# A change to a kernel

A Trainium2 kernel in Tile for eight cores. Each change is traced through the code before it is run; then its result is given, and at the end why.

## The inputs

From the reference program:

~~~python
D_MODEL = 1024
BATCH = 1
SEQ = 128
DEPTH = 1
DEC_BATCH = 1
DEC_SEQ = 512
PAST_LEN = 128
GRID_W = 64
N_HEADS = 6
HEAD_DIM = 64
V_DIM = 2 * HEAD_DIM
ATTN_QK_WIDTH = N_HEADS * 2 * HEAD_DIM
ATTN_V_WIDTH = N_HEADS * V_DIM
N_FOURIER_GROUPS = 4
FOURIER_GROUP_DIM = 64
FOURIER_WIDTH = N_FOURIER_GROUPS * FOURIER_GROUP_DIM
IN_WIDTH = 2 * ATTN_QK_WIDTH + ATTN_V_WIDTH + FOURIER_WIDTH + 2 * D_MODEL
N_EXPERTS = 16
CAPACITY_FACTOR = 2
D_FF = 2816
ROPE_THETA = 10000.0
Q_BLOCK = 128
EPS = 1e-6
SUBLN_EPS = 1e-5
N_MOD = 6
kernel_name = 'hybrid_diffusion_diffattn_fnet_ec'
_drawn_inputs = setup_float32
def setup_float32(seed: int = 0) -> dict:
    key = jax.random.key(0)
    ks = jax.random.split(key, 32)
    f32 = jnp.float32
    nrm = lambda k, shape, s: jax.random.normal(k, shape, f32) * s
    return {
        'x_prompt': nrm(ks[0], (BATCH, SEQ, D_MODEL), 1.0),
        'x_sample': nrm(ks[1], (DEC_BATCH, DEC_SEQ, D_MODEL), 1.0),
        'c': nrm(ks[2], (DEC_BATCH, D_MODEL), 1.0),
        'cache_k': nrm(ks[3], (DEC_BATCH, DEPTH, N_HEADS, PAST_LEN, 2 * HEAD_DIM), 1.0),
        'cache_v': nrm(ks[4], (DEC_BATCH, DEPTH, N_HEADS, PAST_LEN, V_DIM), 1.0),
        'c_ctx': nrm(ks[5], (D_MODEL,), 1.0),
        'w_mod': nrm(ks[6], (DEPTH, D_MODEL, N_MOD * D_MODEL), 0.5 * D_MODEL ** -0.5),
        'b_mod': nrm(ks[7], (DEPTH, N_MOD * D_MODEL), 0.02),
        'g_pre_mix': 1.0 + nrm(ks[8], (DEPTH, D_MODEL), 0.02),
        'g_post_mix': 1.0 + nrm(ks[9], (DEPTH, D_MODEL), 0.02),
        'g_pre_ffn': 1.0 + nrm(ks[10], (DEPTH, D_MODEL), 0.02),
        'g_post_ffn': 1.0 + nrm(ks[11], (DEPTH, D_MODEL), 0.02),
        'w_in': nrm(ks[12], (DEPTH, D_MODEL, IN_WIDTH), D_MODEL ** -0.5),
        'lam_q1': nrm(ks[13], (DEPTH, HEAD_DIM), 0.1),
        'lam_k1': nrm(ks[14], (DEPTH, HEAD_DIM), 0.1),
        'lam_q2': nrm(ks[15], (DEPTH, HEAD_DIM), 0.1),
        'lam_k2': nrm(ks[16], (DEPTH, HEAD_DIM), 0.1),
        'g_subln': 1.0 + nrm(ks[17], (DEPTH, V_DIM), 0.02),
        'w_proj_attn': nrm(ks[18], (DEPTH, ATTN_V_WIDTH, D_MODEL), ATTN_V_WIDTH ** -0.5),
        'w_proj_fourier': nrm(ks[19], (DEPTH, FOURIER_WIDTH, D_MODEL), FOURIER_WIDTH ** -0.5),
        'w_out': nrm(ks[20], (DEPTH, D_MODEL, D_MODEL), D_MODEL ** -0.5),
        'w_router': nrm(ks[21], (DEPTH, D_MODEL, N_EXPERTS), D_MODEL ** -0.5),
        'w_gate': nrm(ks[22], (DEPTH, N_EXPERTS, D_MODEL, D_FF), D_MODEL ** -0.5),
        'w_up': nrm(ks[23], (DEPTH, N_EXPERTS, D_MODEL, D_FF), D_MODEL ** -0.5),
        'w_down': nrm(ks[24], (DEPTH, N_EXPERTS, D_FF, D_MODEL), D_FF ** -0.5),
    }
def setup_float32(seed=0):
    import zlib
    import numpy as np
    out = dict(_drawn_inputs(seed))
    spreads = {}
    factors = {'g_post_ffn': 8.0, 'lam_k1': 2.902, 'lam_k2': 2.874, 'g_subln': 3.295}
    for name, (base, spread) in spreads.items():
        noise = np.random.default_rng([zlib.crc32(name.encode()), seed]).standard_normal(out[name].shape)
        drawn = base * np.exp(spread * noise) if base else spread * noise
        out[name] = __import__('jax').numpy.asarray(drawn.astype(out[name].dtype))
    for name, factor in factors.items():
        out[name] = (out[name] * factor).astype(out[name].dtype)
    return out
def setup_inputs():
    return {k: jnp.asarray(v).astype(jnp.bfloat16) for k, v in setup_float32(0).items()}
~~~

## The kernel

This version passes the check below. Parts that the changes do not touch are left out, as marked.

~~~python
import numpy as np
import concourse.bass as bass
from concourse import mybir
C8 = ("core_a", "core_b", "hbm")
F32 = mybir.dt.float32
BF = mybir.dt.bfloat16
ACT = mybir.ActivationFunctionType
ALU = mybir.AluOpType
AX = mybir.AxisListType
GROUPS = [list(range(8))]
NF = 2816
def input_shard_spec():
    e = (None, C8, None, None)
    return {"w_gate": e, "w_up": e, "w_down": e, "w_mod": (None, None, C8), "b_mod": (None, C8)}
def _tables():
# ... lines 16 to 18 left out
    ident = np.eye(128)
    swap = np.zeros((128, 128))
    for dst in range(128):
        i = dst % 32
        if i < 16:
            swap[dst + 16, dst] = -1.0
        else:
            swap[dst - 16, dst] = 1.0
# ... lines 27 to 32 left out
    consta = np.concatenate([ident, swap, i2, np.cos(ar), np.sin(ar)], 1).astype(np.float32)
# ... lines 34 to 46 left out
    return consta, constb, msk
def kernel(tc, ins, outs):
    nc = tc.nc
    V, S, G, T, SY = nc.vector, nc.scalar, nc.gpsimd, nc.tensor, nc.sync
    consta, constb, msk = _tables()
    d_ca = nc.inline_tensor(consta, name="consta")
    d_cb = nc.inline_tensor(constb, name="constb")
    d_msk = nc.inline_tensor(msk, name="mskt")
    pid = SY.partition_id()
    head = pid % 6
    def mm(out, lhsT, rhs, start, stop):
        return T.matmul(out, lhsT, rhs, start=start, stop=stop, skip_group_check=True)
    def hl(hi, lo, src, eng=None):
        S.copy(hi, src)
        V.tensor_tensor(lo, src, hi, ALU.subtract)
    wg, wu, wd = ins["w_gate"], ins["w_up"], ins["w_down"]
    last_w = []
    def wdma(out, in_):
        i = SY.dma_start(out=out, in_=in_)
        if len(last_w) >= 3:
            tc.add_manual_dep(
                i.ins, last_w[-3].ins.name, mybir.DependencyInfo(mybir.DependencyClass.Sync, mybir.DependencyReason.DATA), reason="pace"
# ... lines 69 to 71 left out
    import contextlib
    st = contextlib.ExitStack()
    with st:
        keep = st.enter_context(tc.sbuf_pool(name="keep", bufs=1))
        psum = st.enter_context(tc.psum_pool(name="psum", bufs=1))
        big = st.enter_context(tc.sbuf_pool(name="big", bufs=1))
        KB = 1024
        class Zone:
            def __init__(self, lo, hi):
                self.pos, self.hi = int((lo - 26) * KB), int((hi - 26) * KB)
            def tile(self, shape, dt, name, bufs=1):
                n = int(np.prod(shape[1:])) * (4 if dt == F32 else 2)
                n = (n + 31) // 32 * 32
                off = self.pos
                self.pos += n * bufs
                assert self.pos <= self.hi, (name, self.pos, self.hi)
                if bufs == 1:
                    return big.tile(shape, dt, name=name, offset=off)
                return lambda i: big.tile(shape, dt, name=f"{name}{i}", offset=off + (i % bufs) * n)
        nbank = [0]
        def bank(name, dt=F32, b=None):
            if b is None:
                b = nbank[0] % 8
                nbank[0] += 1
            return psum.tile([128, 512 if dt == F32 else 1024], dt, name=name, tag=f"ps{b}")
# ... lines 97 to 126 left out
        ident = keep.tile([128, 128], F32, name="identf")
        i2 = keep.tile([128, 64], F32, name="i2")
        idb = keep.tile([128, 128], BF, name="idb")
        ones = keep.tile([128, 128], F32, name="ones")
# ... lines 131 to 133 left out
        iota = keep.tile([128, 64], F32, name="iota")
        msks = keep.tile([128, 2], F32, name="msks")
        vT = keep.tile([128, 64], F32, name="vT")
        mall = keep.tile([128, 48, 2], F32, name="mall")
        a1x = keep.tile([128, 8, 80], F32, name="a1x")
        a2x = keep.tile([128, 8, 80], F32, name="a2x")
        g2x = keep.tile([128, 8, 80], F32, name="g2x")
        s2x = keep.tile([128, 8, 80], F32, name="s2x")
        xTo = keep.tile([128, 8, 80], F32, name="xTo")
        epsb = keep.tile([128, 1], F32, name="epsb")
# ... lines 144 to 150 stand in the diff
        att = Zone(99, 131)
        four = Zone(131, 171)
        wpo = Zone(171, 203)
        gpay = mix.tile([128, 8, 2, 80], F32, name="gpay")
        grec = mix.tile([128, 8, 2, 80], F32, name="grec")
        opay = mix.tile([128, 8, 2, 80], BF, name="opay")
        orec = mix.tile([128, 8, 2, 80], BF, name="orec")
# ... lines 158 to 169 stand in the diff
        SY.dma_start(out=xt[:, 2:4], in_=xsrc[:, 2:4])
        SY.dma_start(out=xt[:, 4], in_=ins["x_prompt"][0])
        G.memset(idb[:], 0.0)
        G.affine_select(idb[:], idb[:], [[-1, 128]], ALU.not_equal, 1.0, base=0, channel_multiplier=1)
        vrow = keep.tile([48, 128], BF, name="vrow")
        G.memset(vrow[:], 0.0)
        G.dma_start(out=vrow[32:38, :], in_=ins["b_mod"][0].rearrange("(k p) -> k p", p=128))
        for j, nm in enumerate(["g_pre_mix", "g_post_mix", "g_pre_ffn", "g_post_ffn"]):
# ... lines 178 to 203 stand in the diff
        V.tensor_tensor(mv[:, :, 2:4], cev, mv[:, :, 0:2], ALU.subtract)
        pm = bank("pm", F32, 0)
        for k in range(8):
            for c in range(6):
                mm(pm[:, c * 4:c * 4 + 4], wm[:, k, c * 128:(c + 1) * 128], mv[:, k, :], k == 0 and c == 0, k == 7)
        pv2 = bank("pv2", BF, 1)
        T.transpose(pv2[:, 0:48], vrow[:], idb[0:48, 0:48])
        V.tensor_copy(vT[:, 0:48], pv2[:, 0:48])
        ms = keep.tile([128, 6, 4], F32, name="ms")
# ... lines 213 to 219 stand in the diff
            )
            cc.wait_inc(cc.sems[0], 16, acquire=[mall[:]])
        def after(i, dep):
            tc.add_manual_dep(
                i.ins, dep.ins.name, mybir.DependencyInfo(mybir.DependencyClass.Sync, mybir.DependencyReason.DATA), reason="pace"
# ... lines 225 to 230 stand in the diff
        ck = mix.tile([128, 128], BF, name="ck")
        SY.dma_start(out=ck[:], in_=ins["cache_k"][0, 0, bass.ds(head, 1)].rearrange("o t d -> (o t) d"))
        vhi = att.tile([128, 6, 128], BF, name="vhi")
        vlo = att.tile([128, 6, 128], BF, name="vlo")
        cb = four.tile([128, 2, 1792], BF, name="cb")
        SY.dma_start(out=cb[:], in_=d_cb[:, :].rearrange("p (a f) -> p a f", a=2))
        lamr = mix.tile([128, 4, 64], BF, name="lamr")
        for j, nm in enumerate(["lam_q1", "lam_k1", "lam_q2", "lam_k2"]):
            G.dma_start(out=lamr[:, j, :], in_=ins[nm][0:1, :].broadcast_to([128, 64]))
        wpa = wpo.tile([128, 6, 1024], BF, name="wpa")
        wpf = wpo.tile([128, 2, 1024], BF, name="wpf")
        wo = wpo.tile([128, 8, 1024], BF, name="wo")
        SY.dma_start(out=wpa[:], in_=ins["w_proj_attn"][0].rearrange("(k p) f -> p k f", p=128))
        SY.dma_start(out=wpf[:], in_=ins["w_proj_fourier"][0].rearrange("(k p) f -> p k f", p=128))
        SY.dma_start(out=wo[:], in_=ins["w_out"][0].rearrange("(k p) f -> p k f", p=128))
        xo = mix.tile([80, 1024], BF, name="xo")
        SY.dma_start(out=xo[0:64], in_=ins["x_sample"][0, bass.ds(pid * 64, 64)])
        SY.dma_start(out=xo[64:80], in_=ins["x_prompt"][0, bass.ds(pid * 16, 16)])
        SY.dma_start(out=wr[:], in_=ins["w_router"][0].rearrange("(k p) e -> p k e", p=128))
# ... lines 250 to 252 left out
            return mall[:, 8 * i:8 * i + 8, :]
        def gv(j):
            return vT[:, 8 * j:8 * j + 8]
        ss = keep.tile([128, 5], F32, name="ss")
        junk = xpool.tile([128, 1024], BF, name="junk")
        xT = hpool.tile([128, 8, 640], BF, name="xT")
        for i in range(5):
            pb = bank("pxt", BF, 4 + i % 4)
            for k in range(8):
# ... lines 262 to 280 stand in the diff
        shm = keep.tile([128, 8, 2, 2], BF, name="shm")
        V.tensor_copy(shm[:, :, :, 0], mod(0))
        V.tensor_tensor(shm[:, :, :, 1], mod(0), shm[:, :, :, 0], ALU.subtract)
        hhi = hpool.tile([128, 8, 640], BF, name="hhi")
        hlo = hpool.tile([128, 8, 640], BF, name="hlo")
        for k in range(8):
            for s, sl in ((0, slice(0, 512)), (1, slice(512, 640))):
# ... lines 288 to 294 stand in the diff
                f = k == 0 and hx is hhi
                l = k == 7 and hx is hlo
                mm(bq[:], win[:, 0, k], hx[:, k, 0:512], f, l)
                mm(bp[:, 0:128], win[:, 0, k], hx[:, k, 512:640], f, l)
                if hx is hhi:
                    mm(bsh[:, 0:4], win[:, 0, k], shm[:, k].rearrange("p s h -> p (s h)"), f, k == 7)
                mm(bk[:], win[:, 1, k], hx[:, k, 0:512], f, l)
# ... lines 302 to 325 stand in the diff
        klo = att.tile([128, 768], BF, name="klo")
# ... lines 327 to 347 stand in the diff
        G.tensor_copy(vhi[:, 1:6], vf[:])
        G.tensor_tensor(vlo[:, 1:6], vf[:], vhi[:, 1:6], ALU.subtract)
        lt = mix.tile([128, 2, 64], F32, name="lt")
        V.tensor_tensor(lt[:], lamr[:, 0::2], lamr[:, 1::2], ALU.mult)
        V.reduce_sum(lam[:, 0:2], lt[:], axis=AX.X)
        S.activation(lam[:, 0:2], lam[:, 0:2], ACT.Exp)
        V.tensor_tensor(lam[:, 2:3], lam[:, 1:2], lam[:, 0:1], ALU.subtract)
# ... lines 355 to 365 stand in the diff
                    mm(b0[:], win[:, 3 + j, k], hx[:, k, 0:512], f, l)
# ... lines 367 to 380 stand in the diff
        alf = att.tile([128, 640], BF, name="al", bufs=2)
        sqf = att.tile([128, 128], F32, name="sq", bufs=2)
        on = att.tile([128, 5, 128], F32, name="on")
        bxs = [bank("bx0", F32, 4), bank("bx1", F32, 5)]
        st_ = {}
        def att_a(qi):
            q0 = qi * 128
            qs = slice(q0, q0 + 128)
            pr = qi == 4
# ... lines 390 to 393 left out
            bs = [bank("bs", F32, 2 * (qi % 2)), bank("bs", F32, 2 * (qi % 2) + 1)]
            if pr:
                for c in range(2):
                    rr = slice(64 * c, 64 * c + 64)
                    o = bs[c][:, 0:128]
                    mm(o, qhi[rr, qs], khi[rr, 640:768], True, False)
                    mm(o, qlo[rr, qs], khi[rr, 640:768], False, False)
                    mm(o, qhi[rr, qs], klo[rr, 640:768], False, True)
                    V.reduce_max(mx[:, c:c + 1], o, axis=AX.X)
                V.tensor_scalar(mx[:, 4:6], mx[:, 0:2], -0.125, None, ALU.mult)
                for c in range(2):
                    S.activation(p[:, c, 0:128], bs[c][:, 0:128], ACT.Exp, scale=0.125, bias=mx[:, 4 + c:5 + c], accum_out=mx[:, 8 + c:9 + c])
            else:
                for c in range(2):
                    rr = slice(64 * c, 64 * c + 64)
                    b = bs[c]
                    mm(b[:], qhi[rr, qs], khi[rr, 128:640], True, False)
                    mm(b[:], qlo[rr, qs], khi[rr, 128:640], False, False)
                    mm(b[:], qhi[rr, qs], klo[rr, 128:640], False, True)
                    o = bxs[c][:, qs]
                    mm(o, qhi[rr, qs], khi[rr, 0:128], True, False)
                    mm(o, qlo[rr, qs], khi[rr, 0:128], False, True)
                    V.reduce_max(mx[:, c:c + 1], b[:], axis=AX.X)
                    V.reduce_max(mx[:, 2 + c:3 + c], o, axis=AX.X)
                V.tensor_tensor(mx[:, 4:6], mx[:, 0:2], mx[:, 2:4], ALU.max)
                V.tensor_scalar(mx[:, 4:6], mx[:, 4:6], -0.125, None, ALU.mult)
                for c in range(2):
                    S.activation(p[:, c, 0:128], bxs[c][:, qs], ACT.Exp, scale=0.125, bias=mx[:, 4 + c:5 + c], accum_out=mx[:, 8 + c:9 + c])
                    S.activation(p[:, c, 128:640], bs[c][:], ACT.Exp, scale=0.125, bias=mx[:, 4 + c:5 + c], accum_out=mx[:, 10 + c:11 + c])
                V.tensor_tensor(mx[:, 8:10], mx[:, 8:10], mx[:, 10:12], ALU.add)
            V.reciprocal(mx[:, 10:12], mx[:, 8:10])
            V.scalar_tensor_tensor(mx[:, 9:10], mx[:, 11:12], lam[:, 2:3], mx[:, 8:9], ALU.mult, ALU.mult)
            V.scalar_tensor_tensor(p[:, 0, 0:nk], p[:, 1, 0:nk], mx[:, 9:10], p[:, 0, 0:nk], ALU.mult, ALU.add)
        def att_b(qi):
            pr = qi == 4
            nk = 128 if pr else 640
            p, mx = st_[qi]
# ... lines 431 to 437 stand in the diff
            hl(ah[:, 0:n4], al[:, 0:n4], pt[:, 0:n4])
            if nt == 5:
                T.transpose(po[:, 128:256], p[:, 0, 512:640], ident[:])
                hl(ah[:, 512:640], al[:, 512:640], po[:, 128:256])
            seq = []
            for t in range(nt):
                vt = 5 if pr else t
                a = slice(t * 128, (t + 1) * 128)
                seq.append((ah[:, a], vhi[:, vt]))
                seq.append((al[:, a], vhi[:, vt]))
                if vt > 0:
                    seq.append((ah[:, a], vlo[:, vt]))
            for n, (l, r) in enumerate(seq):
                mm(po[:, 0:128], l, r, n == 0, n == len(seq) - 1)
            sq = sqf(qi)
            S.activation(sq[:], po[:, 0:128], ACT.Square, scale=mx[:, 10:11], accum_out=mx[:, 0:1])
            G.tensor_scalar(mx[:, 1:2], mx[:, 0:1], 1.0 / 128, 1e-5, ALU.mult, ALU.add)
            G.tensor_tensor(mx[:, 1:2], mx[:, 1:2], nhalf[:, 0:1], ALU.pow)
            V.tensor_scalar(on[:, qi], po[:, 0:128], mx[:, 10:11], mx[:, 1:2], ALU.mult, ALU.mult)
        bt = xz.tile([128, 8, 128], F32, name="bt")
        bh = four.tile([128, 5, 128], BF, name="bh")
        bl = four.tile([128, 5, 128], BF, name="bl")
        def dmm(out, terms):
            seq = []
            for idx, toff, r in terms:
                rh = cb[:, 0, 0:1536].rearrange("p (a t) -> p a t", a=3)[:, toff:toff + 2, r * 128:(r + 1) * 128]
                rl = cb[:, 1, 0:1536].rearrange("p (a t) -> p a t", a=3)[:, toff:toff + 2, r * 128:(r + 1) * 128]
                h_, l_ = (vhi[:, 5], vlo[:, 5]) if idx == 5 else (bh[:, idx], bl[:, idx])
                seq += [(h_, rh), (l_, rh), (h_, rl)]
            for n, (l, rr_) in enumerate(seq):
                mm(out, l, rr_, n == 0, n == len(seq) - 1)
        xh = four.tile([128, 2, 640], BF, name="xh")
        xl = four.tile([128, 2, 640], BF, name="xl")
        fmm = att.tile([128, 640], F32, name="fmm")
        def fft_a():
            G.tensor_tensor(bt[:, 6:8], vf[:, 0:2], vf[:, 2:4], ALU.add)
            G.tensor_tensor(bt[:, 2:4], vf[:, 0:2], vf[:, 2:4], ALU.subtract)
            G.tensor_tensor(bt[:, 0], bt[:, 6], bt[:, 7], ALU.add)
            G.tensor_tensor(bt[:, 1], bt[:, 6], bt[:, 7], ALU.subtract)
# ... lines 477 to 486 stand in the diff
                dstl = xl[:, :, 0:512].rearrange("p a (u r) -> p a r u", r=4)[:, :, r]
            else:
# ... lines 489 to 521 stand in the diff
        G.tensor_copy(kvp[:, 1], vhi[:, 5])
        free_zone(49, 89)
        gsub = keep.tile([128, 1], F32, name="gsub")
        V.tensor_scalar(gsub[:], vT[:, 38:39], 1.0 - (0.8 - 0.6 * float(np.exp(0.0))), msks[:, 0:1], ALU.mult, ALU.mult)
        pay = four.tile([128, 640], F32, name="pay")
        for i0, n in ((0, 4), (4, 1)):
            pt = bank("pot", F32, 6 + i0 // 4)
            for i in range(n):
                T.transpose(pt[:, i * 128:(i + 1) * 128], on[:, i0 + i], ident[:])
            sl = slice(i0 * 128, (i0 + n) * 128)
            V.scalar_tensor_tensor(pay[:, sl], pt[:, 0:n * 128], gsub[:], fmm[:, sl], ALU.mult, ALU.add)
        for sl, d0, w in ((slice(0, 512), 0, 64), (slice(512, 640), 64, 16)):
            hi = opay[:, :, 0, d0:d0 + w]
            lo = opay[:, :, 1, d0:d0 + w]
            hl(hi, lo, pay[:, sl].rearrange("p (s t) -> p s t", s=8))
        with tc.collective(replica_groups=GROUPS, shared_outs=[grec[:], orec[:], kvr[:]], sems=3) as cc:
            cc.remote_dma_broadcast_einops(
                grec[:].rearrange("p s a t -> p s (a t)"), gpay[:].rearrange("p s a t -> p s (a t)"), remote_sem=cc.sems[0], rearrange="R p S f -> S p R f"
            )
            cc.wait_inc(cc.sems[0], 16, acquire=[grec[:]])
# ... lines 542 to 548 left out
            cc.wait_inc(cc.sems[2], 16, acquire=[orec[:]])
        G.memset(bd[:], 0.0)
        G.memset(bd[0:64, 0:64], 1.0)
        G.memset(bd[64:128, 64:128], 1.0)
        G.memset(epsb[:], 1e-6)
        G.memset(win_t[:], 1e-37)
        for hh in range(2):
            G.affine_select(win_t[64 * hh:64 * hh + 64, :], win_t[64 * hh:64 * hh + 64, :], [[1, 960]], ALU.is_ge, 0.0, base=-448, channel_multiplier=-1)
        G.memset(winp[:], 1e-37)
        G.affine_select(winp[:], winp[:], [[1, 128]], ALU.is_ge, 0.0, base=0, channel_multiplier=-1)
# ... lines 559 to 564 stand in the diff
        V.tensor_copy(xTo[:], pxo[:, 0:640].rearrange("p (k t) -> p k t", k=8))
        tb = keep.tile([128, 8, 2, 3], F32, name="tb")
        V.tensor_tensor(tb[:, :, :, 0], mod(2), gv(1).unsqueeze(2).broadcast_to([128, 8, 2]), ALU.mult)
        V.tensor_tensor(tb[:, :, :, 1], mod(5), gv(3).unsqueeze(2).broadcast_to([128, 8, 2]), ALU.mult)
        V.tensor_scalar(tb[:, :, :, 2], mod(4), 1.0, None, ALU.add)
        V.tensor_tensor(tb[:, :, :, 2], tb[:, :, :, 2], gv(2).unsqueeze(2).broadcast_to([128, 8, 2]), ALU.mult)
        for s, sl in ((0, slice(0, 64)), (1, slice(64, 80))):
            w = sl.stop - sl.start
            for dst, src in ((a1x, tb[:, :, s, 0]), (a2x, tb[:, :, s, 1]), (g2x, tb[:, :, s, 2]), (s2x, mod(3)[:, :, s])):
                G.tensor_copy(dst[:, :, sl], src.unsqueeze(2).broadcast_to([128, 8, w]))
        for h in range(6):
            SY.dma_start(out=outs[2][0, 0, h], in_=kvr[:, h, 0])
            SY.dma_start(out=outs[3][0, 0, h], in_=kvr[:, h, 1])
# ... lines 578 to 582 left out
        mgh = tok.tile([128, 8, 80], BF, name="mgh")
        taf = tok.tile([128, 4, 80], F32, name="ta", bufs=1)
        tff = tok.tile([128, 4, 80], F32, name="tf", bufs=1)
        mgl = tok.tile([128, 8, 80], BF, name="mgl")
        for hf in range(2):
            pa, pf = bank("pa"), bank("pfb")
            for d4 in range(4):
                dt_ = hf * 4 + d4
                ds_ = slice(dt_ * 128, dt_ * 128 + 128)
                o = slice(d4 * 80, d4 * 80 + 80)
                for e in range(6):
                    for a in range(2):
                        mm(pa[:, o], wpa[:, e, ds_], orec[:, e, a], e == 0 and a == 0, e == 5 and a == 1)
                for e in range(2):
                    for a in range(2):
# ... lines 598 to 607 stand in the diff
            py = bank("py")
            for e4 in range(4):
                es = slice((hf * 4 + e4) * 128, (hf * 4 + e4 + 1) * 128)
                o = slice(e4 * 80, e4 * 80 + 80)
                for k in range(8):
                    mm(py[:, o], wo[:, k, es], mgh[:, k], k == 0, False)
                    mm(py[:, o], wo[:, k, es], mgl[:, k], False, k == 7)
            h4 = slice(hf * 4, hf * 4 + 4)
            v = py[:, 0:320].rearrange("p (k t) -> p k t", k=4)
            S.activation(ysq[:, h4], v, ACT.Square)
            V.tensor_copy(yT[:, h4], v)
        def norm_rstd(sqt, name):
            b = bank("pn")
            for k in range(8):
                mm(b[:, 0:80], ones[:], sqt[:, k], k == 0, k == 7)
            r = tok.tile([128, 80], F32, name=name)
            S.activation(r[:], b[:, 0:80], ACT.Sqrt, scale=1.0 / 1024, bias=epsb[:])
            V.reciprocal(r[:], r[:])
            return r[:].unsqueeze(1).broadcast_to([128, 8, 80])
        x1 = keep.tile([128, 8, 80], F32, name="x1")
        r1 = norm_rstd(ysq, "r1")
        V.tensor_tensor(yT[:], yT[:], r1, ALU.mult)
        V.tensor_tensor(yT[:], yT[:], a1x[:], ALU.mult)
        V.tensor_tensor(x1[:], xTo[:], yT[:], ALU.add)
# ... lines 632 to 634 left out
        V.tensor_tensor(h2[:], x1[:], r2, ALU.mult)
        V.tensor_tensor(h2[:], h2[:], g2x[:], ALU.mult)
        V.tensor_tensor(h2[:], h2[:], s2x[:], ALU.add)
# ... lines 638 to 642 left out
        pl = bank("pl")
        for k in range(8):
            mm(pl[:, 0:16], h2d[:, k], wrf[:, k], k == 0, k == 7)
        pl2 = bank("pl2")
# ... lines 647 to 650 left out
        for src, np_ in ((pl, 128), (pl2, 16)):
            sm = keep.tile([128, 2], F32, name=f"sm{np_}")
            ex = keep.tile([128, 16], F32, name=f"ex{np_}")
            V.reduce_max(sm[0:np_, 0:1], src[0:np_, 0:16], axis=AX.X, negate=True)
            S.activation(ex[0:np_], src[0:np_, 0:16], ACT.Exp, bias=sm[0:np_, 0:1], accum_out=sm[0:np_, 1:2])
            V.reciprocal(sm[0:np_, 1:2], sm[0:np_, 1:2])
            if np_ == 128:
                ev = ex[:].rearrange("p (s e) -> p s e", e=2)
                V.tensor_scalar(apay[0:64], ev[0:64, :, 0], sm[0:64, 1:2], None, ALU.mult)
                V.tensor_scalar(apay[64:128], ev[64:128, :, 1], sm[64:128, 1:2], None, ALU.mult)
            else:
                V.tensor_scalar(appay[:].rearrange("p s e -> p (s e)"), ex[0:16], sm[0:16, 1:2], None, ALU.mult)
        h2r = tok2.tile([80, 1024], BF, name="h2r")
        for hf in range(2):
            ph = bank("ph")
            for k4 in range(4):
                T.transpose(ph[0:80, k4 * 128:(k4 + 1) * 128], h2[:, hf * 4 + k4], ident[:])
            S.copy(h2r[:, hf * 512:(hf + 1) * 512], ph[0:80, :])
# ... lines 669 to 672 left out
        with tc.collective(replica_groups=GROUPS, shared_outs=[a1[:], apr[:], h2s[:], h2p[:]], sems=4) as cc:
            cc.remote_dma_broadcast_einops(a1[:].unsqueeze(2), apay[:].unsqueeze(2), remote_sem=cc.sems[0], rearrange="R p S f -> S p R f")
# ... lines 675 to 684 left out
        V.tensor_tensor(rd[:], i2[:].unsqueeze(1).broadcast_to([128, 8, 64]), a1[:].unsqueeze(2).broadcast_to([128, 8, 64]), ALU.mult)
        prow = bank("prow")
# ... lines 687 to 689 left out
        for r in range(8):
            V.scalar_tensor_tensor(jk[:], prow[:], a1[:, r:r + 1], win_t[:, 448 - 64 * r:960 - 64 * r], ALU.subtract, ALU.is_ge, accum_out=rank[:, r:r + 1])
        rdp = tok2.tile([128, 2, 128], F32, name="rdp")
        V.tensor_tensor(rdp[:], ident[:].unsqueeze(1).broadcast_to([128, 2, 128]), apr[:].unsqueeze(2).broadcast_to([128, 2, 128]), ALU.mult)
        prp = bank("prp")
        mm(prp[:, 0:256], ones[:], rdp[:].rearrange("p a b -> p (a b)"), True, True)
        rankp = keep.tile([128, 2], F32, name="rankp")
        for e in range(2):
            V.scalar_tensor_tensor(jk[:, 0:128], prp[:, e * 128:(e + 1) * 128], apr[:, e:e + 1], winp[:], ALU.subtract, ALU.is_ge, accum_out=rankp[:, e:e + 1])
        oh = tok2.tile([64, 8, 2, 64], BF, name="oh")
        ohp = tok2.tile([128, 2, 16], BF, name="ohp")
        for e in range(2):
            ps = slice(64 * e, 64 * e + 64)
            V.tensor_tensor(oh[:, :, e], iota[ps].unsqueeze(1).broadcast_to([64, 8, 64]), rank[ps].unsqueeze(2).broadcast_to([64, 8, 64]), ALU.is_equal)
        V.tensor_tensor(ohp[:], iota[:, 0:16].unsqueeze(1).broadcast_to([128, 2, 16]), rankp[:].unsqueeze(2).broadcast_to([128, 2, 16]), ALU.is_equal)
        for hf in range(2):
            pxe = bank("pxe")
            for k4 in range(4):
                ks = slice((hf * 4 + k4) * 128, (hf * 4 + k4 + 1) * 128)
# ... lines 709 to 711 left out
            for e in range(2):
                (S.copy if e else V.tensor_copy)(xe[:, hf * 4:hf * 4 + 4, e, 0:64], pv4[:, :, e])
        pxp = bank("pxp")
# ... lines 715 to 722 left out
        for e in range(2):
            G.tensor_tensor(ohg[:, :, e], oh[:, :, e], a1b[:, e].unsqueeze(2).broadcast_to([64, 8, 64]), ALU.mult)
        ohgp = tok2.tile([128, 2, 16], BF, name="ohgp")
        G.tensor_tensor(ohgp[:], ohp[:], apr[:].unsqueeze(2).broadcast_to([128, 2, 16]), ALU.mult)
        for e in range(2):
            G.memset(pg[e][:], 0.0)
            pt = bank("ptg", BF)
# ... lines 730 to 732 left out
            pt2 = bank("ptg2", BF)
# ... lines 734 to 743 left out
        for e in range(2):
            hid = hidf(e)
            for j0, j1 in groups:
                n = (j1 - j0) * 80
                bg, bu = bank("bg"), bank("bu")
                for b, wch in ((bg, 0), (bu, 1)):
                    for j in range(j0, j1):
                        jj, a = j // 2, j % 2
                        o = slice((j - j0) * 80, (j - j0 + 1) * 80)
# ... lines 753 to 758 left out
                V.tensor_tensor(hid[:, j0:j1].rearrange("p j t -> p (j t)"), sg[:, 0:n], bu[:, 0:n], ALU.mult)
# ... lines 760 to 762 left out
            pd = [bank("pd"), bank("pd")]
# ... lines 764 to 768 left out
            S.copy(ye[e][:, 0:512], pd[0][0:80, :])
# ... lines 770 to 774 left out
        for k in range(8):
            for hf in range(2):
                b = bank("pcb")
                for e in range(2):
                    mm(b[:, 0:320], ye[e][:, k * 128:(k + 1) * 128], pg[e][:, hf * 4:hf * 4 + 4].rearrange("p r t -> p (r t)"), e == 0, e == 1)
                (S.copy if hf else V.tensor_copy)(cp[:, hf * 4:hf * 4 + 4, k], b[:, 0:320].rearrange("p (r t) -> p r t", r=4))
# ... lines 781 to 785 left out
        for hf in range(2):
            b = bank("psm")
            for r in range(8):
                mm(b[:, 0:320], idb[:], cr[:, r, hf * 320:(hf + 1) * 320], r == 0, r == 7)
            h4 = slice(hf * 4, hf * 4 + 4)
            v = b[:, 0:320].rearrange("p (k t) -> p k t", k=4)
            S.activation(y2q[:, h4], v, ACT.Square)
            V.tensor_tensor(y2[:, h4], v, a2x[:, h4], ALU.mult)
        b = bank("pn2")
        for k in range(8):
            mm(b[:, 0:80], ones[:], y2q[:, k], k == 0, k == 7)
        r3 = fp.tile([128, 80], F32, name="r3")
        S.activation(r3[:], b[:, 0:80], ACT.Sqrt, scale=1.0 / 1024, bias=epsb[:])
        V.reciprocal(r3[:], r3[:])
        V.tensor_tensor(y2[:], y2[:], r3[:].unsqueeze(1).broadcast_to([128, 8, 80]), ALU.mult)
        V.tensor_tensor(y2[:], y2[:], x1[:], ALU.add)
        fr = fp.tile([80, 1024], BF, name="fr")
        for hf in range(2):
            ph = bank("phf")
            for k4 in range(4):
                T.transpose(ph[0:80, k4 * 128:(k4 + 1) * 128], y2[:, hf * 4 + k4], ident[:])
            (S.copy if hf else V.tensor_copy)(fr[:, hf * 512:(hf + 1) * 512], ph[0:80, :])
# ... lines 808 to 811 left out
        SY.dma_start(out=outs[1][0].rearrange("(r p) d -> p r d", r=8), in_=fin[0:64])
        S.dma_start(out=outs[0][0].rearrange("(r p) d -> p r d", r=8), in_=fin[64:80])
~~~

## The check

Each version is built for the chip and then run in the instruction-level simulator with its race detector on. The run must end, and the outputs must be finite and agree with the reference within bounds. A version can fail by a data race, a semaphore race, a deadlock, NaN or inf, wrong values, a read of memory that it has not written, or a refusal by the build. The simulator fills memory that was never written with NaN and refuses most reads of bytes that still belong to an earlier tile. Tile gives a tile its slot at its first write; tiles of one tag take their slots in the order in which the code first writes them, while other ready work may be reordered; a deadlock over slots is found when the kernel is built.

## Change 1, to the kernel above

~~~diff
--- before.py
+++ after.py
@@ -144,7 +144,7 @@
         wr = keep.tile([128, 8, 16], BF, name="wr")
         wrf = keep.tile([128, 8, 16], F32, name="wrf")
         lam = keep.tile([128, 4], F32, name="lam")
-        nhalf = keep.tile([128, 8], F32, name="nhalf")
+        nhalf = keep.tile([128, 10], F32, name="nhalf")
         mix = Zone(26, 49)
         hpool = Zone(49, 89)
         xpool = Zone(99, 131)
@@ -158,12 +158,12 @@
         kvp = mix.tile([128, 2, 128], BF, name="kvp")
         kvr = mix.tile([128, 8, 2, 128], BF, name="kvr")
         vrc = keep.tile([16, 128], BF, name="vrc")
-        S.dma_start(out=vrc[0:8, :], in_=ins["c"][0].rearrange("(k p) -> k p", p=128))
-        S.dma_start(out=vrc[8:16, :], in_=ins["c_ctx"].rearrange("(k p) -> k p", p=128))
+        SY.dma_start(out=vrc[0:8, :], in_=ins["c"][0].rearrange("(k p) -> k p", p=128))
+        SY.dma_start(out=vrc[8:16, :], in_=ins["c_ctx"].rearrange("(k p) -> k p", p=128))
         wm = xpool.tile([128, 8, 768], BF, name="wm")
         wmsrc = ins["w_mod"][0].rearrange("(k p) f -> p k f", p=128)
         for kh in range(2):
-            SY.dma_start(out=wm[:, 4 * kh:4 * kh + 4], in_=wmsrc[:, 4 * kh:4 * kh + 4])
+            S.dma_start(out=wm[:, 4 * kh:4 * kh + 4], in_=wmsrc[:, 4 * kh:4 * kh + 4])
         xt = xpool.tile([128, 5, 1024], BF, name="xt")
         xsrc = ins["x_sample"][0].rearrange("(i p) d -> p i d", p=128)
         SY.dma_start(out=xt[:, 0:2], in_=xsrc[:, 0:2])
@@ -178,26 +178,23 @@
             G.dma_start(out=vrow[8 * j:8 * j + 8, :], in_=ins[nm][0].rearrange("(k p) -> k p", p=128))
         G.dma_start(out=vrow[38:39, :], in_=ins["g_subln"][0:1, :])
         G.memset(ones[:], 1.0)
-        G.memset(nhalf[:], -0.5)
+        G.memset(nhalf[:, 0:5], -0.5)
+        G.memset(nhalf[:, 5:10], 0.5)
         G.tensor_copy(ident[:], idb[:])
-        ca = four.tile([128, consta.shape[1]], F32, name="ca")
-        SY.dma_start(out=ca[:], in_=d_ca[:, :])
-        swap = ca[:, 128:256]
-        rCf, rSf = ca[:, 320:832], ca[:, 832:1344]
         win = hpool.tile([128, 5, 8, 128], BF, name="win")
         winsrc = ins["w_in"][0].rearrange("(k p) f -> p k f", p=128)
         def win_load(j, base):
             return SY.dma_start(out=win[:, j], in_=winsrc[:, :, bass.ds(pid * 128 + base, 128)])
         win_load(0, 0)
+        man_st = contextlib.ExitStack()
+        man_st.enter_context(tc.manual_schedule(engines={mybir.EngineType.PE}))
         pv = bank("pv", BF, 1)
         T.transpose(pv[:, 0:16], vrc[:], idb[0:16, 0:16])
         cnd = keep.tile([128, 16], F32, name="cnd")
         V.tensor_copy(cnd[:], pv[:, 0:16])
         ce = keep.tile([128, 16], F32, name="ce")
-        S.activation(ce[:], cnd[:], ACT.Exp, scale=-1.0)
-        V.tensor_scalar(ce[:], ce[:], 1.0, None, ALU.add)
-        V.reciprocal(ce[:], ce[:])
-        V.tensor_tensor(ce[:], ce[:], cnd[:], ALU.mult)
+        S.activation(ce[:], cnd[:], ACT.Tanh, scale=0.5)
+        V.scalar_tensor_tensor(ce[:], ce[:], 1.0, cnd[:], ALU.add, ALU.mult)
         mv = keep.tile([128, 8, 4], BF, name="mv")
         cev = ce[:].rearrange("p (s k) -> p k s", s=2)
         V.tensor_copy(mv[:, :, 0:2], cev)
@@ -213,7 +210,7 @@
         mloc = keep.tile([128, 6, 2], F32, name="mloc")
         V.tensor_copy(ms[:], pm[:, 0:24].rearrange("p (c s) -> p c s", s=4))
         V.tensor_tensor(mloc[:], ms[:, :, 0:2], ms[:, :, 2:4], ALU.add)
-        mready = V.tensor_tensor(mloc[:], mloc[:], vT[:, 32:38].unsqueeze(2).broadcast_to([128, 6, 2]), ALU.add)
+        mready = V.scalar_tensor_tensor(mloc[:], mloc[:], 0.5, vT[:, 32:38].unsqueeze(2).broadcast_to([128, 6, 2]), ALU.mult, ALU.add)
         with tc.collective(replica_groups=GROUPS, shared_outs=[mall[:]], sems=1) as cc:
             cc.remote_dma_broadcast_einops(
                 mall[:].rearrange("p (r c) s -> p r (c s)", r=8), mloc[:].rearrange("p c s -> p (c s)"), remote_sem=cc.sems[0], repeat="R p f -> S p R f"
@@ -225,6 +222,10 @@
             )
         after(win_load(1, 768), mready)
         win_load(2, 1536)
+        ca = four.tile([128, consta.shape[1]], F32, name="ca")
+        SY.dma_start(out=ca[:], in_=d_ca[:, :])
+        swap = ca[:, 128:256]
+        rCf, rSf = ca[:, 320:832], ca[:, 832:1344]
         win_load(3, 2560)
         win_load(4, 3584)
         SY.dma_start(out=msks[:], in_=d_msk[bass.ds(pid, 1)].rearrange("o p t -> (o p) t"))
@@ -262,19 +263,30 @@
                 T.transpose(pb[:, k * 128:(k + 1) * 128], xt[:, i, k * 128:(k + 1) * 128], idb[:])
             V.tensor_copy(xT[:, :, i * 128:(i + 1) * 128], pb[:].rearrange("p (a b) -> p a b", a=8))
             S.activation(junk[:], xt[:, i], ACT.Square, accum_out=ss[:, i:i + 1])
-        rst = keep.tile([128, 5], F32, name="rst")
-        G.tensor_scalar(ss[:], ss[:], 1.0 / 1024, 1e-6, ALU.mult, ALU.add)
-        G.tensor_tensor(rst[:], ss[:], nhalf[:, 0:5], ALU.pow)
+        rst = keep.tile([128, 10], F32, name="rst")
         rd5 = xpool.tile([128, 5, 128], F32, name="rd5")
-        V.tensor_tensor(rd5[:], ident[:].unsqueeze(1).broadcast_to([128, 5, 128]), rst[:].unsqueeze(2).broadcast_to([128, 5, 128]), ALU.mult)
+        rd6 = xpool.tile([128, 5, 128], F32, name="rd6")
         rstb = four.tile([128, 640], F32, name="rstb")
-        b0, b1 = bank("brs0", F32, 2), bank("brs1", F32, 3)
-        mm(b0[:], ones[:], rd5[:, 0:4].rearrange("p a b -> p (a b)"), True, True)
-        mm(b1[:, 0:128], ones[:], rd5[:, 4], True, True)
-        S.copy(rstb[:, 0:512], b0[:])
-        S.copy(rstb[:, 512:640], b1[:, 0:128])
         stdr = four.tile([2, 640], F32, name="stdr")
-        V.reciprocal(stdr[:], rstb[0:2, :])
+        def rows():
+            G.tensor_scalar(rst[:, 0:5], ss[:], 1.0 / 1024, 1e-6, ALU.mult, ALU.add)
+            G.tensor_copy(rst[:, 5:10], rst[:, 0:5])
+            G.tensor_tensor(rst[:], rst[:], nhalf[:], ALU.pow)
+            idv = ident[:].unsqueeze(1).broadcast_to([128, 5, 128])
+            G.tensor_tensor(rd5[:], idv, rst[:, 0:5].unsqueeze(2).broadcast_to([128, 5, 128]), ALU.mult)
+            G.tensor_tensor(rd6[:], idv, rst[:, 5:10].unsqueeze(2).broadcast_to([128, 5, 128]), ALU.mult)
+        def rows_mm():
+            b0, b1 = bank("brs0", F32, 2), bank("brs1", F32, 5)
+            mm(b0[:], ones[:], rd5[:, 0:4].rearrange("p a b -> p (a b)"), True, True)
+            mm(b1[:, 0:128], ones[:], rd5[:, 4], True, True)
+            b2 = bank("brs2", F32, 6)
+            mm(b2[0:2, :], ones[:, 0:2], rd6[:, 0:4].rearrange("p a b -> p (a b)"), True, True)
+            mm(b1[0:2, 128:256], ones[:, 0:2], rd6[:, 4], True, True)
+            S.copy(rstb[:, 0:512], b0[:])
+            S.copy(rstb[:, 512:640], b1[:, 0:128])
+            S.copy(stdr[:, 0:512], b2[0:2, :])
+            S.copy(stdr[:, 512:640], b1[0:2, 128:256])
+        rows()
         gs1 = keep.tile([128, 8, 2], F32, name="gs1")
         V.tensor_scalar(gs1[:], mod(1), 1.0, None, ALU.add)
         V.tensor_tensor(gs1[:], gs1[:], gv(0).unsqueeze(2).broadcast_to([128, 8, 2]), ALU.mult)
@@ -288,7 +300,7 @@
                 g_ = gs1[:, k, s:s + 1]
                 S.activation(hhi[:, k, sl], xT[:, k, sl], ACT.Copy, scale=g_)
                 V.scalar_tensor_tensor(hlo[:, k, sl], xT[:, k, sl], g_, hhi[:, k, sl], ALU.mult, ALU.subtract)
-        bq, bk, bv, bp = bank("bq", F32, 0), bank("bk", F32, 1), bank("bv", F32, 2), bank("bp", F32, 3)
+        bq, bk, bp = bank("bq", F32, 0), bank("bk", F32, 1), bank("bp", F32, 3)
         bsh = bank("bsh", F32, 4)
         for k in range(8):
             for hx in (hhi, hlo):
@@ -302,24 +314,10 @@
                 mm(bp[:, 128:256], win[:, 1, k], hx[:, k, 512:640], False, l)
                 if hx is hhi:
                     mm(bsh[:, 4:8], win[:, 1, k], shm[:, k].rearrange("p s h -> p (s h)"), False, k == 7)
-        bsv = bank("bsv", F32, 5)
-        for s in range(2):
-            for k in range(8):
-                mm(bsv[0:2, s * 128:(s + 1) * 128], shm[:, k, s], win[:, 2, k], k == 0, k == 7)
-        swv = four.tile([2, 256], F32, name="swv")
-        S.copy(swv[:], bsv[0:2, 0:256])
-        for k in range(8):
-            for hx in (hhi, hlo):
-                f = k == 0 and hx is hhi
-                for i in range(4):
-                    mm(bv[:, i * 128:(i + 1) * 128], hx[:, k, i * 128:(i + 1) * 128], win[:, 2, k], f and i == 0, False)
-                mm(bp[:, 256:384], hx[:, k, 512:640], win[:, 2, k], f, False)
-        for i in range(4):
-            mm(bv[:, i * 128:(i + 1) * 128], stdr[:, i * 128:(i + 1) * 128], swv[:, 0:128], False, True)
-        mm(bp[:, 256:384], stdr[:, 512:640], swv[:, 128:256], False, True)
-        SY.dma_start(out=vhi[:, 0, :], in_=ins["cache_v"][0, 0, bass.ds(head, 1)].rearrange("o t d -> (o t) d"))
+            if k == 2:
+                rows_mm()
+        bv = bank("bv", F32, 2)
         zb = keep.tile([128, 4, 2], F32, name="zb")
-        V.reduce_sum(zb[:, 0:2], bsh[:, 0:8].rearrange("p (j s h) -> p j s h", j=2, s=2), axis=AX.X)
         qhi = att.tile([128, 640], BF, name="qhi")
         qlo = att.tile([128, 640], BF, name="qlo")
         khi = att.tile([128, 768], BF, name="khi")
@@ -327,21 +325,49 @@
         vf = four.tile([128, 5, 128], F32, name="vf")
         zff = four.tile([128, 640], F32, name="zf", bufs=2)
         t2f = four.tile([128, 512], F32, name="t2", bufs=2)
+        swv = four.tile([2, 256], F32, name="swv")
+        V.reduce_sum(zb[:, 0:2], bsh[:, 0:8].rearrange("p (j s h) -> p j s h", j=2, s=2), axis=AX.X)
+        for j, src in enumerate((bq, bk)):
+            zf = zff(j)
+            V.tensor_tensor(zf[:, 0:512], src[:], rstb[:, 0:512], ALU.mult)
+            S.activation(zf[:, 0:512], zf[:, 0:512], ACT.Identity, bias=zb[:, j, 0:1])
+        def vmm(k):
+            for hx in (hhi, hlo):
+                f = k == 0 and hx is hhi
+                for i in range(4):
+                    mm(bv[:, i * 128:(i + 1) * 128], hx[:, k, i * 128:(i + 1) * 128], win[:, 2, k], f and i == 0, False)
+                mm(bp[:, 256:384], hx[:, k, 512:640], win[:, 2, k], False, False)
+        def rope(j):
+            pofs, hi_, lo_, o = ((0, qhi, qlo, 0), (128, khi, klo, 128))[j]
+            zf, t2 = zff(j), t2f(j)
+            sw = bank("sw", F32, 6 + j)
+            mm(sw[:], swap, zf[:, 0:512], True, True)
+            G.tensor_tensor(zf[:, 0:512], zf[:, 0:512], rCf, ALU.mult)
+            V.tensor_tensor(zf[:, 512:640], bp[:, pofs:pofs + 128], rstb[:, 512:640], ALU.mult)
+            S.activation(zf[:, 512:640], zf[:, 512:640], ACT.Identity, bias=zb[:, j, 1:2])
+            V.tensor_tensor(t2[:], sw[:], rSf, ALU.mult)
+            V.tensor_tensor(zf[:, 0:512], zf[:, 0:512], t2[:], ALU.add)
+            hl(hi_[:, o:o + 640], lo_[:, o:o + 640], zf[:])
+        for k in range(3):
+            vmm(k)
+        rope(0)
+        for k in range(3, 5):
+            vmm(k)
+        rope(1)
+        bsv = bank("bsv", F32, 5)
+        for s in range(2):
+            for k in range(8):
+                mm(bsv[0:2, s * 128:(s + 1) * 128], shm[:, k, s], win[:, 2, k], k == 0, k == 7)
+        S.copy(swv[:], bsv[0:2, 0:256])
+        for k in range(5, 8):
+            vmm(k)
+        for i in range(4):
+            mm(bv[:, i * 128:(i + 1) * 128], stdr[:, i * 128:(i + 1) * 128], swv[:, 0:128], False, True)
+        mm(bp[:, 256:384], stdr[:, 512:640], swv[:, 128:256], False, True)
+        SY.dma_start(out=vhi[:, 0, :], in_=ins["cache_v"][0, 0, bass.ds(head, 1)].rearrange("o t d -> (o t) d"))
         pc = bank("pc", BF, 5)
         T.transpose(pc[:, 0:128], ck[:], idb[:])
         V.tensor_copy(khi[:, 0:128], pc[:, 0:128])
-        for j, (src, pofs, hi_, lo_, o) in enumerate(((bq, 0, qhi, qlo, 0), (bk, 128, khi, klo, 128))):
-            zf, t2 = zff(j), t2f(j)
-            V.tensor_tensor(zf[:, 0:512], src[:], rstb[:, 0:512], ALU.mult)
-            S.activation(zf[:, 0:512], zf[:, 0:512], ACT.Identity, bias=zb[:, j, 0:1])
-            sw = bank("sw", F32, 6 + j)
-            mm(sw[:], swap, zf[:, 0:512], True, True)
-            V.tensor_tensor(zf[:, 512:640], bp[:, pofs:pofs + 128], rstb[:, 512:640], ALU.mult)
-            S.activation(zf[:, 512:640], zf[:, 512:640], ACT.Identity, bias=zb[:, j, 1:2])
-            G.tensor_tensor(zf[:, 0:512], zf[:, 0:512], rCf, ALU.mult)
-            V.tensor_tensor(t2[:], sw[:], rSf, ALU.mult)
-            V.tensor_tensor(zf[:, 0:512], zf[:, 0:512], t2[:], ALU.add)
-            hl(hi_[:, o:o + 640], lo_[:, o:o + 640], zf[:])
         for i in range(4):
             S.activation(vf[:, i], bv[:, i * 128:(i + 1) * 128], ACT.Copy, scale=rst[:, i:i + 1])
         S.activation(vf[:, 4], bp[:, 256:384], ACT.Copy, scale=rst[:, 4:5])
@@ -355,11 +381,12 @@
         V.tensor_scalar(lam[:, 2:3], lam[:, 2:3], -(0.8 - 0.6 * float(np.exp(0.0))), None, ALU.add)
         xz = Zone(59, 69)
         gef = xz.tile([128, 640], F32, name="ge", bufs=2)
-        def gate(j, ba, bb):
-            ge = gef(j)
-            b0 = bank("bg0", F32, ba)
-            b1 = bank("bg1", F32, bb)
-            for k in range(8):
+        gb = {}
+        def gate_mm(j, ba, bb, k0, k1):
+            if k0 == 0:
+                gb[j] = bank("bg0", F32, ba), bank("bg1", F32, bb)
+            b0, b1 = gb[j]
+            for k in range(k0, k1):
                 for hx in (hhi, hlo):
                     f = k == 0 and hx is hhi
                     l = k == 7 and hx is hlo
@@ -367,14 +394,15 @@
                     mm(b1[:, 0:128], win[:, 3 + j, k], hx[:, k, 512:640], f, l)
                     if hx is hhi:
                         mm(b1[:, 128:132], win[:, 3 + j, k], shm[:, k].rearrange("p s h -> p (s h)"), False, k == 7)
-            V.reduce_sum(zb[:, 2 + j], b1[:, 128:132].rearrange("p (s h) -> p s h", s=2), axis=AX.X, negate=True)
+        def gate_fin(j):
+            ge = gef(j)
+            b0, b1 = gb[j]
+            V.reduce_sum(zb[:, 2 + j], b1[:, 128:132].rearrange("p (s h) -> p s h", s=2), axis=AX.X)
+            V.tensor_scalar(zb[:, 2 + j], zb[:, 2 + j], 0.5, None, ALU.mult)
             V.tensor_tensor(ge[:, 0:512], b0[:], rstb[:, 0:512], ALU.mult)
             V.tensor_tensor(ge[:, 512:640], b1[:, 0:128], rstb[:, 512:640], ALU.mult)
-            S.activation(ge[:, 0:512], ge[:, 0:512], ACT.Exp, scale=-1.0, bias=zb[:, 2 + j, 0:1])
-            S.activation(ge[:, 512:640], ge[:, 512:640], ACT.Exp, scale=-1.0, bias=zb[:, 2 + j, 1:2])
-            G.tensor_scalar(ge[:], ge[:], 1.0, None, ALU.add)
-            V.reciprocal(gpay[:, :, j, 0:64], ge[:, 0:512].rearrange("p (s t) -> p s t", s=8))
-            V.reciprocal(gpay[:, :, j, 64:80], ge[:, 512:640].rearrange("p (s t) -> p s t", s=8))
+            S.activation(gpay[:, :, j, 0:64], ge[:, 0:512].rearrange("p (s t) -> p s t", s=8), ACT.Tanh, scale=0.5, bias=zb[:, 2 + j, 0:1])
+            S.activation(gpay[:, :, j, 64:80], ge[:, 512:640].rearrange("p (s t) -> p s t", s=8), ACT.Tanh, scale=0.5, bias=zb[:, 2 + j, 1:2])
         pfn = att.tile([128, 2, 640], F32, name="p", bufs=2)
         mxf = att.tile([128, 12], F32, name="mx", bufs=2)
         ahf = att.tile([128, 640], BF, name="ah", bufs=2)
@@ -431,7 +459,7 @@
             ah, al = ahf(qi), alf(qi)
             nt = nk // 128
             pt = bank("pt", F32, 6)
-            po = bank("po", F32, 7)
+            po = misc
             for t in range(min(nt, 4)):
                 T.transpose(pt[:, t * 128:(t + 1) * 128], p[:, 0, t * 128:(t + 1) * 128], ident[:])
             n4 = min(nt, 4) * 128
@@ -477,10 +505,9 @@
             G.tensor_tensor(bt[:, 4], vf[:, 3], vf[:, 1], ALU.subtract)
             G.tensor_copy(bh[:], bt[:, 0:5])
             G.tensor_tensor(bl[:], bt[:, 0:5], bh[:], ALU.subtract)
-        def fft_b(r, b):
+        def fft_b(r):
             terms = [[(0, 0, 0)], [(2, 0, 1), (4, 1, 1)], [(1, 0, 2)], [(2, 0, 3), (3, 1, 3)], [(5, 0, 0)]][r]
-            pb = bank("pf", F32, b)
-            o = pb[:, 0:256].rearrange("p (a u) -> p a u", a=2)
+            o = misc[:, 256:512].rearrange("p (a u) -> p a u", a=2)
             dmm(o, terms)
             if r < 4:
                 dsth = xh[:, :, 0:512].rearrange("p a (u r) -> p a r u", r=4)[:, :, r]
@@ -489,33 +516,42 @@
                 dsth, dstl = xh[:, :, 512:640], xl[:, :, 512:640]
             S.activation(dsth, o, ACT.Copy, scale=2.0 if r == 4 else 1.0)
             V.scalar_tensor_tensor(dstl, o, 2.0 if r == 4 else 1.0, dsth, ALU.mult, ALU.subtract)
-        def fft_c(sl, b):
-            pb = bank("pfm", F32, b)
-            n = sl.stop - sl.start
+        def fft_c(t0, n):
+            o = misc[:, 256:256 + n]
+            sl = slice(t0, t0 + n)
             seq = []
             for a in range(2):
                 cs = slice(1536 + a * 128, 1536 + a * 128 + 128)
                 seq += [(cb[:, 0, cs], xh[:, a, sl]), (cb[:, 1, cs], xh[:, a, sl]), (cb[:, 0, cs], xl[:, a, sl])]
             for m, (l, r) in enumerate(seq):
-                mm(pb[:, 0:n], l, r, m == 0, m == 5)
-            S.activation(fmm[:, sl], pb[:, 0:n], ACT.Copy, scale=msks[:, 1:2])
-        gate(0, 6, 7)
+                mm(o, l, r, m == 0, m == 5)
+            S.activation(fmm[:, sl], o, ACT.Copy, scale=msks[:, 1:2])
         fft_a()
         att_a(0)
+        gate_mm(0, 6, 7, 0, 4)
         att_a(1)
+        gate_mm(0, 6, 7, 4, 8)
+        gate_fin(0)
+        misc = bank("misc", F32, 7)
         att_b(0)
         att_a(2)
+        fft_b(0)
+        fft_b(1)
         att_b(1)
+        fft_b(2)
         att_a(3)
+        fft_b(3)
+        fft_b(4)
         att_b(2)
         att_a(4)
-        gate(1, 4, 5)
+        fft_c(0, 256)
+        gate_mm(1, 4, 5, 0, 4)
+        fft_c(256, 256)
         att_b(3)
-        for r in range(5):
-            fft_b(r, [2, 3, 0, 1, 2][r])
+        fft_c(512, 128)
+        gate_mm(1, 4, 5, 4, 8)
         att_b(4)
-        fft_c(slice(0, 512), 3)
-        fft_c(slice(512, 640), 0)
+        gate_fin(1)
         pk = bank("pk", BF, 1)
         T.transpose(pk[:, 0:128], khi[:, 640:768], idb[:])
         S.copy(kvp[:, 0], pk[:, 0:128])
@@ -559,6 +595,7 @@
         G.iota(iota[:], [[1, 64]], base=0, channel_multiplier=0, allow_small_or_imprecise_dtypes=True)
         G.tensor_copy(wrf[:], wr[:])
         G.tensor_copy(i2[:], ca[:, 256:320])
+        man_st.close()
         pxo = bank("pxo", BF)
         for k in range(8):
             T.transpose(pxo[:, k * 80:(k + 1) * 80], xo[:, k * 128:(k + 1) * 128], idb[0:80, 0:80])
@@ -598,10 +635,11 @@
                         mm(pf[:, o], wpf[:, e, ds_], orec[:, 6 + e, a], e == 0 and a == 0, e == 1 and a == 1)
             ta, tf = taf, tff
             h4 = slice(hf * 4, hf * 4 + 4)
-            V.tensor_tensor(ta[:], pa[:, 0:320].rearrange("p (k t) -> p k t", k=4), grec[:, h4, 0], ALU.mult)
-            V.tensor_tensor(tf[:], pf[:, 0:320].rearrange("p (k t) -> p k t", k=4), grec[:, h4, 1], ALU.mult)
+            V.scalar_tensor_tensor(ta[:], grec[:, h4, 0], 1.0, pa[:, 0:320].rearrange("p (k t) -> p k t", k=4), ALU.add, ALU.mult)
+            V.scalar_tensor_tensor(tf[:], grec[:, h4, 1], 1.0, pf[:, 0:320].rearrange("p (k t) -> p k t", k=4), ALU.add, ALU.mult)
             V.tensor_tensor(ta[:], ta[:], tf[:], ALU.add)
-            hl(mgh[:, h4], mgl[:, h4], ta[:])
+            S.activation(mgh[:, h4], ta[:], ACT.Copy, scale=0.5)
+            V.scalar_tensor_tensor(mgl[:, h4], ta[:], 0.5, mgh[:, h4], ALU.mult, ALU.subtract)
         yT = tok.tile([128, 8, 80], F32, name="yT")
         ysq = tok.tile([128, 8, 80], F32, name="ysq")
         for hf in range(2):
~~~

### Trace

1. The diff, in order.
- `nhalf` grows to 10 columns, half -0.5 and half 0.5.
- `vrc` loads move to SY and `wm` loads move to S.
- `ca` is allocated and loaded after `win_load(2, 1536)`.
- `man_st` pins PE to program order until `man_st.close()`.
- `ce` uses Tanh, and `mloc` takes a factor 0.5.
- `rst` has 10 columns, `rd6` is new, and `stdr` comes from PSUM through `rows_mm` (banks 2, 5, 6).
- The v projection is split into `vmm` and interleaved with `rope`; `bp[:, 256:384]` loses its start flag.
- The gate becomes `gate_mm`/`gate_fin` with Tanh.
- `po`, `pf` and `pfm` become columns of one bank-7 tile, `misc`.
- The merge applies `(grec + 1)` and 0.5.

2. Does the Tanh algebra hold? Sigmoid is 0.5(1 + tanh(x/2)). `ce` becomes (tanh(c/2) + 1)·c, twice silu. The product through `wm` is linear, and `mloc` becomes 0.5·(sum) + `vT`, so the bias is not halved. The only printed reader of `ce` is `cev`. For the gate, `zb` is summed without negate and then halved; the argument is 0.5·ge + 0.5·zb. The merge forms `(grec + 1)·pa`, adds the two parts, and then `mgh` is 0.5·ta and `mgl` is 0.5·ta - mgh. Each merge instruction has one PSUM input, `pa` or `pf`, within the Trainium skill's PSUM rule of one tensor input from PSUM for VectorE. Values agree.

3. Are `rows` and `stdr` right? `rst[:, 0:5]` is the mean square plus eps, copied to 5:10. The power with `nhalf` gives 1/std in 0:5 and std in 5:10, so `vf`'s `rst[:, 4:5]` is still the reciprocal. `rd6` is five diagonals; `ones[:, 0:2]` sums each to a row on two partitions. `b2[0:2, :]` carries tokens 0..511 and `b1[0:2, 128:256]` carries 512..639. The copies fill all 640 columns of `stdr` before the closing v matmuls. In bank 5 the second start clears bits of quadrant 0 while columns 0:128 are already complete; the data stays. `nhalf[:, 0:1]` in `att_b` is still -0.5. G touches only SBUF here.

4. Space. `xpool` holds wm 12288, xt 10240, junk 2048, rd5 2560 and rd6 2560, which is 29696 of 32768. `rd6` lies at 27136..29696 and overlaps `on` (25216..27776) and `fmm` (27776..30336). `on` is first written in `att_b(0)` and `fmm` in `fft_c`, both after `rows_mm` is the last reader of `rd6`. In `four`, `ca` is still allocated before `cb`, and `swv` only moves within the zone: the end is 40704 of 40960. `keep` grows by 64 bytes of padding.

5. Is `ca` read before its load? `swap` and `rCf` are used in `rope`, and `i2` copies near the end. All follow the new DMA in program order.

6. Does `bp[:, 256:384]` accumulate onto stale data without a start? The first q matmul into `bp` at k = 0 has start True. The Trainium skill's PSUM page says this clears the whole 2 KiB bank's bits on the written quadrants, here all four. Columns 256:384 are untouched by q and k, so vmm(0)'s first write finds clear bits and overwrites; k = 1..7 and the `stdr` term add. In the q/k loop the k slice 128:256 uses the same property. `bv` clears bank 2 at i = 0 only, and i = 1..3 overwrite. `rope(0)` reads `bp[:, 0:128]` between vmm(2) and vmm(3); those columns are closed, and Tile serializes two engines on one bank within a tensor.

7. Bank tags, in first-write order, with PE in program order.
- ps2: brs0, bv, bs. `bv` follows the `rstb` copy.
- ps5: pxt, brs1, bsv, pc, bx1, gate-1 b1. Each follows the readers of its predecessor.
- ps6: pxt, brs2, sw, gate-0 b0, pt, then a later `pot`.
- ps7: pxt, sw, gate-0 b1, misc, then a later `pot`.
- ps4: two pxt, bsh, bx0, gate-1 b0.

Can PE block on something behind itself? `rows_mm` at k = 2 waits for G's diagonals, fed by S's squares and `ident`; no projection result is needed. `pm` precedes the x transposes, so `mready`, the mod collective and `mall` arrive without later PE work. `gate_mm(0)` needs `sw` readers finished, which rely on matmuls already issued. `misc` first writes after `gate_fin(0)` read bank 7. `gate_mm(1, 4, 5, 0, 4)` follows `att_a(3)`, the last user of `bxs`; `att_a(4)` takes the prompt branch on banks 0 and 1. No cycle shows.

8. Can `misc` lose sums? Columns 0:128 hold the attention result, 128:256 the fifth transpose, 256:512 the Fourier work. Two open groups would be broken by a start clear. In `att_b` the matmuls of `seq` are consecutive on PE; `fft_b` issues its 3, 6 or 9 or so matmuls consecutively, `fft_c` its six. With PE pinned, no group is open when another starts, and the Trainium skill states that MATMULs complete in program order. A start clears bits, not data, so `po[:, 128:256]` remains readable. The count for r = 1, two terms, is exactly six. Reads by S and V in bank 7 against PE writes are within one tile and thus serialized.

9. Fourier order and double buffers. `fft_b(0..3)` fill `xh[:, :, 0:512]` before `fft_c(0, 256)`; `fft_b(4)` fills 512:640 before `fft_c(512, 128)`. The three calls cover 256 + 256 + 128 = 640 columns, and the widest ends at column 512 of the bank. `misc` is bound before its first call in `att_b(0)`. `p` and `mx`: `att_a(2)` reuses slot 0 after `att_b(0)`, and `att_a(4)` after `att_b(2)`, so two slots suffice.

10. Gate halves. k 0..3 then 4..7 use the same `gb[j]` tiles; start occurs only at k = 0, and b1's 128:132 columns start on bits cleared by that flag. `att_a(1)` between halves uses banks 2..5, away from 6 and 7; between gate 1's halves come banks 6 and 7 only, away from 4 and 5. `ge` and `bt` take the xT region after `hhi`/`hlo` have read it.

11. DMA moves. S may issue plain DMAs, and Tile tracks the completion of `wm`. The internals of `manual_schedule` are not described, and lines 97 to 126 are left out; neither shows a fault.

12. Weighing: no printed line produces a failure. The riskiest new access is the shared `misc` bank under several start flags; pinned PE order with consecutive groups closes it, and the unstarted `bp` slice is closed by the bank-wide clear at k = 0. The forecast is a pass, with residual doubt about pinned PE order and slots.

Verdict before the run: it passes the check (chance of passing: 82 in 100).

### Result

The version failed with a data race.

~~~text
concourse.bass_interp.WorkerRaceCondition: Worker process crashed during simulation: 1 (exit code 1), 2 (exit code 1), 3 (exit code 1), 4 (exit code 1), 5 (exit code 1), 6 (exit code 1), 7 (exit code 1), 8 (exit code 1)
Worker 1 raised bass_rust.RaceCondition: Single-core race (core 0)
READ(zf0_514) without proper synchronization with prior op WRITE(zf0_478) which is Activation instruction #30, but this READ is only synchronized with Activation instructions through #27.
Prior Instruction I-480 : ACT Activation wait:S[DVE_88]>=44 out=[dt.float32@zf0_478_set:[[640, 128], [1, 512]]] in=[dt.float32@zf0_478_set:[[640, 128], [1, 512]], dt.float32@zb_470_set:[[8, 128], [1, 1]], 1, 0] func=ActivationFunctionType.Identity  update:S[Activation_88]++1 layer=timed_kernel
Current Instruction I-517 :  PE Matmult wait:S[Activation_88]>=25 out=[dt.float32@sw_516_set:[[512, 128], [1, 512]]] in=[dt.float32@zf0_514_set:[[640, 128], [1, 512]], dt.float32@ca_236_set+128:[[1344, 128], [1, 128]]] start_tensor_calc=True stop_tensor_calc=True tile_size=(128, 128) tile_position=(0, 0)  update:S[PE_88]++1 layer=timed_kernel
Prior Instruction Traceback:
File "kernel.py", line 333, in kernel
S.activation(zf[:, 0:512], zf[:, 0:512], ACT.Identity, bias=zb[:, j, 0:1])
Current Instruction Traceback:
File "kernel.py", line 353, in kernel
rope(0)
File "kernel.py", line 344, in rope
mm(sw[:], swap, zf[:, 0:512], True, True)
File "kernel.py", line 58, in mm
return T.matmul(out, lhsT, rhs, start=start, stop=stop, skip_group_check=True)
~~~

## Trying a fix

The message names two tiles. Prior I-480, the ACT `Identity` (Activation #30), writes `zf0_478` in the loop over `(bq, bk)`. Current I-517, the PE matmul of `rope(0)`, reads `zf0_514`; its own wait covers Activation only through #27. Both come from `zff(0)`: each call of the lambda that `Zone.tile` returns makes a new tile at the same offset. Change 1 split the old loop in two and calls `zff(j)` in both halves, so `rope` reads a tile that has no write recorded, from bytes the first tile filled. Nothing orders matmul after the bias add. `rope(1)` has the same slip. A repair must carry one tile object per `j` across both halves. `t2f(j)` and `gef(j)` are called once per `j`, and `gb` and `st_` already carry theirs, so only `zf` needs it.

~~~diff
--- before.py
+++ after.py
@@ -328,6 +328,7 @@
         swv = four.tile([2, 256], F32, name="swv")
         V.reduce_sum(zb[:, 0:2], bsh[:, 0:8].rearrange("p (j s h) -> p j s h", j=2, s=2), axis=AX.X)
+        zfs = [zff(0), zff(1)]
         for j, src in enumerate((bq, bk)):
-            zf = zff(j)
+            zf = zfs[j]
             V.tensor_tensor(zf[:, 0:512], src[:], rstb[:, 0:512], ALU.mult)
             S.activation(zf[:, 0:512], zf[:, 0:512], ACT.Identity, bias=zb[:, j, 0:1])
@@ -340,5 +341,5 @@
         def rope(j):
             pofs, hi_, lo_, o = ((0, qhi, qlo, 0), (128, khi, klo, 128))[j]
-            zf, t2 = zff(j), t2f(j)
+            zf, t2 = zfs[j], t2f(j)
             sw = bank("sw", F32, 6 + j)
             mm(sw[:], swap, zf[:, 0:512], True, True)
~~~

The matmul, the G product and the later adds now use the tile that V and S wrote, so Tile orders each after its writer. The two slots are 2560 bytes apart and the zone total stays 40704 of 40960. The new PE wait rests on q and k matmuls issued earlier, so no cycle arises. The shared `misc` bank and the pinned order have not yet been run past this point; a hidden second fault is the main doubt. Chance of passing: 85 in 100.

The patched version passed the check.

The pass bears out the cause and shows no second fault behind it; the patched version was not run on a chip. The patch cures the fault: one tile per `j` adds only the waits that the data needs. It gives up no part of the change, neither the split loop nor the interleaving of `vmm` with `rope`. The printed code shows no other place to mend. One reading is loose: the message prints the matmul's own wait as `>=25`, while #27 is how far it counts the read as synchronized.

## Why change 1 failed

The deciding rule comes from the code and the message: Tile takes dependencies from a tile's own access history, so a second tile over the same bytes does not inherit the writers of the first. Of tiles placed by offset that overlap, the first write of a later tile waits for the last use of the earlier one; the matmul read `zf0_514` before that tile had any write, so it waited for nothing of `zf0_478`. In the original kernel one `zff(j)` call per iteration served both the write and the matmul, which protected them.

A chip is exposed too: its engines run in parallel and synchronize only through semaphores, so unsynchronized access to the same memory is a real hazard there.

The trace in hindsight. Step 5 was the nearest miss: it checked the operands of `rope` only for `ca` ("`swap` and `rCf` are used in `rope`") and never asked who writes the `zf` read there. Step 9 counted the two slots of `p` and `mx` without testing what a second call with the same index returns. The printed `return lambda i: big.tile(...)` answers that, and the diff shows the call both in the loop and in `rope`, where the removed loop had one. `st_` in the attention code, which step 9 did not examine, carries `p, mx = st_[qi]` across functions for that purpose.

Step 8 also miscounted. `fft_b` issues 3, 6, 3, 6 and 3 matmuls, never 9; its conclusion about consecutive groups is unaffected, and the patched version passed with the shared `misc` bank as the change wrote it. Step 12's claim that no printed line produces a failure falls with the `zf` fault.

To carry over. When a change splits one loop body into a writer and a later function that reads what it wrote, check that both use the same tile object: a helper that calls `big.tile` again at the same offset gives the reader no dependency on the writer.
